# A change to a kernel

A Trainium2 kernel in Tile. Each change is traced through the code before it is run; then its result is given, and at the end why.

## The inputs

From the reference program:

~~~python
D_MODEL = 2048
BATCH = 1
SEQ = 256
DEPTH = 1
HEAD_DIM = 128
NORM_EPS = 1e-6
SB_HEADS = 8
SB_WIDTH = SB_HEADS * HEAD_DIM
SB_BLOCK = 128
CONV_WIDTH = 1024
CONV_KERNEL = 31
SGU_WIDTH = 1024
SGU_GROUPS = 8
SGU_CHUNK = 128
DIL_PATTERNS = ((128, 1), (512, 4), (2048, 16))
DIL_NGROUPS = 3
DIL_SLOTS = 8
DIL_WIDTH = DIL_SLOTS * HEAD_DIM
DIL_BLOCK = 128
N_BRANCH = 4
BRANCH_WIDTH = 1024
IN_SIZES = (SB_WIDTH, SB_WIDTH, SB_WIDTH, SB_WIDTH,
            CONV_WIDTH, CONV_WIDTH, CONV_WIDTH,
            SGU_WIDTH, SGU_WIDTH, SGU_WIDTH,
            DIL_NGROUPS * DIL_WIDTH, DIL_NGROUPS * DIL_WIDTH,
            DIL_WIDTH, DIL_WIDTH)
IN_WIDTH = 18432
kernel_name = "hybrid_sb_conv_sgu_dilated_block"
_first_inputs = setup_inputs
_narrow_inputs = setup_inputs
~~~

The reference program's inputs, by name, type and shape:

~~~text
x: float32 [1, 256, 2048]
norm_g: float32 [1, 2048]
w_in: float32 [1, 2048, 18432]
conv_w: float32 [1, 31, 1024]
conv_b: float32 [1, 1024]
conv_ln_g: float32 [1, 1024]
conv_ln_b: float32 [1, 1024]
sgu_ln_g: float32 [1, 1024]
sgu_ln_b: float32 [1, 1024]
sgu_w: float32 [1, 8, 128, 128]
sgu_b: float32 [1, 8, 128]
w_branch: float32 [1, 4, 1024, 2048]
w_gate: float32 [1, 2048, 8192]
b_gate: float32 [1, 8192]
w_out: float32 [1, 2048, 2048]
final_g: float32 [2048]
~~~

## The kernel

This version passes the check below.

~~~python
from contextlib import ExitStack
import numpy as np
import concourse.bass as bass
import concourse.tile as tile
from concourse import mybir
from concourse._compat import with_exitstack
F32 = mybir.dt.float32
F32R = mybir.dt.float32r
AF = mybir.ActivationFunctionType
ALU = mybir.AluOpType
AX = mybir.AxisListType
P = 128
S = 256
D = 2048
KD = D // P
BW = 1024
KB = BW // P
NH = 8
TAPS = 31
EPS = 1e-6
SCALE = 128 ** -0.5
NEG = -1.0e30
LOAD_AHEAD = 5
ADD_AHEAD = 4
SPLIT_AHEAD = 2
OFF = dict(a_q=0, a_k=1024, a_v=2048, a_g=3072, b_a=4096, b_b=5120, b_g=6144,
           c_u=7168, c_v=8192, c_g=9216, d_q=10240, d_k=13312, d_v=16384, d_g=17408)
BRANCH = dict(a=0, b=1, c=2, d=3)
def weight_plan():
    plan = []
    for n in ("b_a", "b_b", "b_g", "a_q", "a_k", "a_g", "c_u", "c_g", "d_g", "d_q", "d_k"):
        plan += [("in", OFF[n] // P + i) for i in range(24 if n in ("d_q", "d_k") else 8)]
    for n in ("d_v", "a_v", "c_v"):
        plan += [("inN", OFF[n] // 512 + c, q) for c in range(2) for q in range(4)]
    plan += [("gateN", g, q) for g in range(16) for q in range(4)]
    plan += [("brN", b, c, q) for b in range(4) for c in range(4) for q in range(2)]
    plan += [("out", c, q) for c in range(4) for q in range(4)]
    return plan
C_ID, C_ONE, C_SEL, C_NEGM, C_TRI = 0, 128, 256, 272, 656
C_K = 272
C_N = 784
V_NG, V_CW, V_CB, V_LG, V_LB = 0, 16, 264, 272, 280
V_N = 288
@with_exitstack
def hybrid_block(ctx: ExitStack, tc, w, x, xT, vec, bg, bgb, cst, dmask, sgu_wT, sgu_lg, sgu_lb, sgu_b, final_g, out):
    nc = tc.nc
    V, A, T = nc.vector, nc.scalar, nc.tensor
    cp = ctx.enter_context(tc.tile_pool(name="cst", bufs=1))
    big = ctx.enter_context(tc.tile_pool(name="big", bufs=1))
    s_p = ctx.enter_context(tc.tile_pool(name="s", bufs=4))
    ph_p = ctx.enter_context(tc.tile_pool(name="ph", bufs=2))
    v_p = ctx.enter_context(tc.tile_pool(name="v", bufs=1))
    st_p = ctx.enter_context(tc.tile_pool(name="st", bufs=6))
    hi_p = ctx.enter_context(tc.tile_pool(name="hi", bufs=3))
    lo_p = ctx.enter_context(tc.tile_pool(name="lo", bufs=3))
    ev_p = ctx.enter_context(tc.tile_pool(name="ev", bufs=2))
    qk_p = ctx.enter_context(tc.tile_pool(name="qk", bufs=4))
    so_p = ctx.enter_context(tc.tile_pool(name="so", bufs=5))
    sm2_p = ctx.enter_context(tc.tile_pool(name="ml", bufs=2))
    sm_p = ctx.enter_context(tc.tile_pool(name="sm", bufs=2))
    dr_p = ctx.enter_context(tc.tile_pool(name="dr", bufs=1, space=bass.MemoryType.DRAM))
    ps_x = ctx.enter_context(tc.tile_pool(name="psx", bufs=2, space=bass.MemoryType.PSUM))
    ps_n = ctx.enter_context(tc.tile_pool(name="psn", bufs=2, space=bass.MemoryType.PSUM))
    ps_t = ctx.enter_context(tc.tile_pool(name="pst", bufs=2, space=bass.MemoryType.PSUM))
    ps_s = ctx.enter_context(tc.tile_pool(name="pss", bufs=2, space=bass.MemoryType.PSUM))
    ctx.enter_context(tc.manual_schedule(engines={mybir.EngineType.PE, mybir.EngineType.Activation, mybir.EngineType.DVE, mybir.EngineType.SP}))
    index = {e: n for n, e in enumerate(weight_plan())}
    used = set()
    def split(hi, lo, src):
        A.activation(hi, src, AF.Copy)
        V.tensor_sub(lo, src, hi.bitcast(F32))
    def new_hi():
        return hi_p.tile([P, 2048], F32R, tag="hi", name="hi")
    def new_lo():
        return lo_p.tile([P, 2048], F32R, tag="lo", name="lo")
    def load(expect):
        used.add(expect)
        st = st_p.tile([P, 2048], F32, tag="st", name="st")
        nc.sync.dma_start(st[:], w[index[expect]])
        return st
    class Job:
        def __init__(self, src, mm, plus=None, post=None, keep=None, split=None, prev=None, size=1.0):
            self.src, self.mm, self.plus, self.post, self.keep, self.split = src, mm, plus, post, keep, split
            self.prev, self.size, self.cut = prev, size, False
        def do_load(self):
            src = self.src
            self.st = None if src is None else src() if callable(src) else load(src)
            self.other = load(self.plus) if self.plus is not None else None
            if self.keep is not None:
                self.keep(self.st)
        def do_add(self):
            if self.other is not None:
                if self.prev is not None and not self.prev.cut:
                    self.prev.do_lo()
                V.tensor_add(self.st[:], self.st[:], self.other[:])
        def do_hi(self):
            if self.split is None:
                self.hl = new_hi()[:], new_lo()[:]
                A.activation(self.hl[0], self.st[:], AF.Copy)
        def do_lo(self):
            if self.split is not None:
                if not self.cut:
                    self.hl = self.split(self.st)
            elif not self.cut:
                V.tensor_sub(self.hl[1], self.st[:], self.hl[0].bitcast(F32))
            self.cut = True
    prog, queue, calls = [], [], {}
    now, mains = [0], [0]
    def later(n, fn):
        t, left = now[0], n
        while left > 0 and t + 1 < len(prog):
            t += 1
            left -= prog[t].size
        calls.setdefault(max(t, now[0] + 1), []).append(fn)
    def when(ready, fn):
        if ready():
            fn()
        else:
            later(0.5, lambda: when(ready, fn))
    def step(n=1):
        for _ in range(min(n, len(queue))):
            prog.append(queue.pop(0))
    def put(job):
        prog.append(job)
        mains[0] += 1
        if mains[0] % 2 == 0:
            step()
    def run():
        n = len(prog)
        stages = ((LOAD_AHEAD, "do_load"), (SPLIT_AHEAD, "do_hi"), (ADD_AHEAD, "do_add"), (SPLIT_AHEAD, "do_lo"))
        begun = [0] * len(stages)
        while now[0] < n:
            t = now[0]
            for k, (ahead, name) in enumerate(stages):
                while begun[k] < min(n, t + ahead + 1):
                    getattr(prog[begun[k]], name)()
                    begun[k] += 1
            job = prog[t]
            job.mm(*job.hl)
            if job.post is not None:
                job.post()
            for fn in calls.pop(t, ()):
                fn()
            now[0] += 1
        while calls:
            for fn in calls.pop(now[0], ()):
                fn()
            now[0] += 1
    vec_sb = cp.tile([P, V_N], F32, name="vec_sb")
    nc.scalar.dma_start(vec_sb[:, 0:V_CW], vec[:, 0:V_CW])
    cst_sb = cp.tile([P, C_K], F32, name="cst_sb")
    warm = sm_p.tile([P, 2], F32, tag="rc", bufs=1, name="warm")
    nc.gpsimd.memset(warm[:], 1.0)
    A.activation(warm[:], warm[:], AF.Copy)
    ident = cst_sb[:, C_ID:C_ID + P]
    ones = cst_sb[:, C_ONE:C_ONE + P]
    def phase(name, dtype=F32):
        return ph_p.tile([P, 2048], dtype, tag="ph", name=name)
    def rsqrt(dst, src, n, shape):
        w = shape[1]
        sc = (so_p.tile([P, 2, w], F32, tag="so", name="rs") if w == S else
              ev_p.tile([P, 2, w], F32, tag=f"rs{w}", bufs=1, name="rs"))
        vp, sq = sc[:, 0, :], sc[:, 1, :]
        V.tensor_scalar(vp, src, 1.0 / n, EPS, op0=ALU.mult, op1=ALU.add)
        A.activation(sq, vp, AF.Sqrt)
        V.reciprocal(dst, sq)
        if shape[1] == 1:
            V.scalar_tensor_tensor(sq, dst, vp, dst, op0=ALU.mult, op1=ALU.mult)
        else:
            V.tensor_mul(sq, dst, dst)
            V.tensor_mul(sq, sq, vp)
        V.tensor_scalar(sq, sq, -0.5, 1.5, op0=ALU.mult, op1=ALU.add)
        V.tensor_mul(dst, dst, sq)
    xt = [phase(f"xt{i}")[:].rearrange("p (k t) -> p k t", k=KB) for i in range(2)]
    xuh = [s_p.tile([P, KB, S], F32R, tag="s", name=f"xuh{i}") for i in range(2)]
    xul = [s_p.tile([P, KB, S], F32R, tag="s", name=f"xul{i}") for i in range(2)]
    xhl = big.tile([P, KD, 2 * S], F32R, tag="xhl", name="xhl")
    rstd = sm_p.tile([P, S], F32, tag="mean", bufs=1, name="rstd")
    rstd_n = cp.tile([P, 2], F32, name="rstd_n")
    def load_x(k, n):
        nc.sync.dma_start(xt[k // 8][:, k % 8:k % 8 + n, :], xT[:, k:k + n, :])
    def norm_g(k):
        return vec_sb[:, V_NG + k:V_NG + k + 1]
    def split_x(k):
        h, l = xuh[k // 8][:, k % 8, :], xul[k // 8][:, k % 8, :]
        A.activation(h, xt[k // 8][:, k % 8, :], AF.Copy, scale=norm_g(k))
        V.scalar_tensor_tensor(l, xt[k // 8][:, k % 8, :], norm_g(k), h.bitcast(F32), op0=ALU.mult, op1=ALU.subtract)
    def h_squares():
        box["red"], rd2 = (so_p.tile([P, 2, S], F32, tag="so", name=n) for n in ("red", "rd2"))
        red = box["red"]
        for q in range(4):
            part = st_p.tile([P, 4, S], F32, tag="st", name="xsq")[:]
            A.activation(part, xt[q // 2][:, 4 * (q % 2):4 * (q % 2) + 4, :], AF.Square)
            V.tensor_reduce((red if q < 2 else rd2)[:, q % 2, :], part.rearrange("p k t -> p t k"),
                            axis=AX.X, op=ALU.add)
        V.tensor_add(red[:], red[:], rd2[:])
    def h_rms():
        red = box["red"]
        pst = ps_s.tile([P, 512], F32, tag="s", name="pst")
        T.matmul(pst[:, :S], ones, red[:, 0, :], start=True, stop=False)
        T.matmul(pst[:, :S], ones, red[:, 1, :], start=False, stop=True)
        rsqrt(rstd[:], pst[:, :S], float(D), [P, S])
    def h_split(q):
        for k in range(4 * q, 4 * q + 4):
            xk = xt[k // 8][:, k % 8, :]
            V.scalar_tensor_tensor(xk, xk, norm_g(k), rstd[:], op0=ALU.mult, op1=ALU.mult)
        ks = slice(4 * q, 4 * q + 4)
        split(xhl[:, ks, 0:S], xhl[:, ks, S:2 * S], xt[q // 2][:, 4 * (q % 2):4 * (q % 2) + 4, :])
    def h_rstd():
        psn = ps_s.tile([P, 512], F32, tag="s", name="psn")
        for b in range(2):
            T.matmul(psn[:, b:b + 1], rstd[0:1, b * P:(b + 1) * P], ones[0:1, 0:1], start=True, stop=True)
        V.tensor_copy(rstd_n[:], psn[:, 0:2])
    box = {}
    def mm_t(ps, weights, rhs):
        hi, lo = weights
        for k in range(KD):
            o = k * P
            def full(start, stop):
                T.matmul(ps[:], hi[:, o:o + P], rhs[:, k, :], start=start, stop=stop)
            def half():
                T.matmul(ps[:, 0:S], lo[:, o:o + P], rhs[:, k, 0:S], start=False, stop=False)
            if k < KD - 1:
                full(k == 0, False)
                half()
            else:
                half()
                full(False, True)
    def ft(name, i):
        return ("in", OFF[name] // P + i)
    def proj_t(e0, e1, hook, funcs=(None, None)):
        box = {}
        def mm(j):
            def fn(hi, lo):
                if j == 0:
                    box["dst"] = qk_p.tile([P, 2, S], F32, tag="qk", name="dst")
                box["ps"] = ps_t.tile([P, 512], F32, tag="t", name="ps")
                mm_t(box["ps"], (hi, lo), xhl)
            return fn
        def post(j):
            def fn():
                dst, ps = box["dst"], box["ps"]
                bt = ev_p.tile([P, S], F32, tag="bt", name="bt")
                A.activation(bt[:], ps[:, S:2 * S], AF.Copy)
                V.tensor_add(dst[:, j, :], ps[:, 0:S], bt[:])
                if funcs[j] is not None:
                    later(1, lambda: A.activation(dst[:, j, :], dst[:, j, :], funcs[j]))
                if j:
                    hook(dst)
            return fn
        for j, e in enumerate((e0, e1)):
            put(Job(e, mm(j), post=post(j)))
    def mm_n(ps, weights, k0, lh, first, last, tbs=(0, 1)):
        hi, lo = weights
        for kk in range(4):
            o = kk * 512
            for tb in tbs:
                st = first and kk == 0
                sp = last and kk == 3
                T.matmul(ps[tb][:], lh(k0 + kk, 0, tb), hi[:, o:o + 512], start=st, stop=False)
                T.matmul(ps[tb][:], lh(k0 + kk, 0, tb), lo[:, o:o + 512], start=False, stop=False)
                T.matmul(ps[tb][:], lh(k0 + kk, 1, tb), hi[:, o:o + 512], start=False, stop=sp)
    def n_banks(i, name):
        pool, tag = ((ps_n, "n"), (ps_t, "t"))[i % 2]
        return [pool.tile([P, 512], F32, tag=tag, name=name) for _ in range(2)]
    def x_lh(k, part, tb):
        return xhl[:, k, part * S + tb * P:part * S + (tb + 1) * P]
    def xu_lh(k, part, tb):
        return (xul if part else xuh)[k // 8][:, k % 8, tb * P:(tb + 1) * P]
    def first_job(q, expect, mm):
        def src():
            used.add(expect)
            st = st_p.tile([P, 2048], F32, tag="st", name="st")
            pieces = (4, 2, 1, 1)[q]
            n = 2048 // pieces
            for c in range(pieces):
                nc.sync.dma_start(st[:, c * n:(c + 1) * n], w[index[expect]][:, c * n:(c + 1) * n])
                if q == 0 and c < 2:
                    load_x(2 * c, 2)
                if q == 1:
                    load_x(4 + 4 * c, 4)
                if q == 2:
                    load_x(12, 4)
            return st
        def cut(st):
            n = 512 if q == 0 else 1024
            hi, lo = new_hi()[:], new_lo()[:]
            for o in range(0, 2048, n):
                for k in range(n // 512):
                    split_x(4 * q + o // 512 + k)
                split(hi[:, o:o + n], lo[:, o:o + n], st[:, o:o + n])
            return hi, lo
        return Job(src, mm, split=cut)
    sx = {}
    def make_sx():
        def pair(name):
            t = st_p.tile([P, 2, KB, P], F32, tag="st", name=name)
            return t[:, 0], t[:, 1]
        def quarter(q, k0, t0):
            V.tensor_add(q, xhl[:, k0:k0 + KB, t0:t0 + P].bitcast(F32), xhl[:, k0:k0 + KB, S + t0:S + t0 + P].bitcast(F32))
        def put(name, src):
            t = s_p.tile([P, 2, KB, P], F32R, tag="s", name=name)
            split(t[:, 0], t[:, 1], src)
            sx[name] = t
        def s1():
            a21, a22 = box["a21"], box["s1"] = pair("a2")
            quarter(a21, 0, P)
            quarter(a22, KB, P)
            V.tensor_sub(a22, a21, a22)
            put("s1", a22)
        def s2():
            a11, _ = box["a11"], box["a12"] = pair("a1")
            quarter(a11, 0, 0)
            V.tensor_sub(box["s1"], box["s1"], a11)
            put("s2", box["s1"])
        def s3():
            V.tensor_sub(box["a11"], box["a11"], box["a21"])
            put("s3", box["a11"])
        def n4():
            quarter(box["a12"], KB, 0)
            V.tensor_add(box["a12"], box["a12"], box["s1"])
            put("n4", box["a12"])
        for i, fn in enumerate((s1, s2, s3, n4)):
            later(i + 1, fn)
    def x_part(name):
        if name in ("a11", "a12", "a22"):
            k0, t0 = (0 if name == "a11" else KB), (P if name == "a22" else 0)
            return lambda k, part: xhl[:, k0 + k, part * S + t0:part * S + t0 + P]
        return lambda k, part: sx[name][:, part, k, :]
    def group(expect, sink, bias=None):
        box, ts, bs = {}, {}, {}
        def tile_of(c, h, j):
            return expect(c, 2 * h + j)
        def keep(name):
            t = box[name[1]] = so_p.tile([P, 512], F32, tag="so", name=name[1])
            A.activation(t[:], box[name[0]][:], AF.Copy)
        def done(tb, c, op, a, b, t):
            if op is not None:
                op(box[t][:], box[a][:], box[b][:])
            sink(tb, c, box[t], op is not None)
        def half(acc, name, j, src, plus=None, first=False, post=None, keep=None, prev=None):
            def mm(hi, lo):
                lh = x_part(name)
                if first and j == 0:
                    pool, tag = (ps_x, "x") if acc == "X" else (ps_n, "n")
                    ps = box[acc] = pool.tile([P, 512], F32, tag=tag, name=acc)
                    if bias is not None and acc != "Y":
                        r = bias + (8 if acc == "Z" else 0)
                        T.matmul(ps[:], sel[:, r:r + 1].to_broadcast([P, P]), bgr[:], start=True, stop=False)
                ps = box[acc]
                fresh = first and j == 0 and (bias is None or acc == "Y")
                for kk in range(4):
                    k, o = 4 * j + kk, kk * 512
                    for i, (part, w_) in enumerate(((0, hi), (0, lo), (1, hi))):
                        T.matmul(ps[:], lh(k, part), w_[:, o:o + 512], start=fresh and kk == i == 0,
                                 stop=j == 1 and kk == 3 and i == 2, skip_group_check=not first)
            return Job(src, mm, plus=plus, post=post if j else None, keep=keep, prev=prev, size=0.5)
        def held(j):
            return lambda: ts[j]
        V_ = V
        p1 = [half("X", "a11", j, tile_of(0, 0, j), first=True, keep=lambda st, j=j: ts.__setitem__(j, st),
                   post=lambda: keep(("X", "p1"))) for j in range(2)]
        p2 = [half("Y", "a12", j, tile_of(0, 1, j), first=True,
                   post=lambda: done(0, 0, V_.tensor_add, "Y", "p1", "p1")) for j in range(2)]
        p5 = [half("Z", "s1", j, held(j), plus=tile_of(1, 0, j), first=True, prev=p1[j],
                   post=lambda: keep(("Z", "p5"))) for j in range(2)]
        p6 = [half("X", "s2", j, held(j), plus=tile_of(1, 1, j), prev=p5[j],
                   post=lambda: keep(("X", "u2"))) for j in range(2)]
        p3 = [half("Z", "n4", j, tile_of(1, 1, j),
                   post=lambda: done(0, 1, V_.tensor_sub, "Z", "u2", "u2")) for j in range(2)]
        p7 = [half("X", "s3", j, tile_of(1, 0, j), plus=tile_of(1, 1, j),
                   post=lambda: done(1, 1, V_.tensor_sub, "p5", "X", "p5")) for j in range(2)]
        p4 = [half("X", "a22", j, held(j), plus=tile_of(0, 1, j), prev=p6[j],
                   post=lambda: done(1, 0, None, "X", "X", "X")) for j in range(2)]
        return p1 + p2 + p5 + p6 + p3 + p7 + p4
    g_dr = dr_p.tile([4, 2, P, D], F32, name="g_dr")
    y_dr = {b: dr_p.tile([P, KB, S], F32, name=f"y_dr_{b}") for b in BRANCH}
    m_dr = dr_p.tile([2, P, D], F32, name="m_dr")
    bgr = cp.tile([P, 512], F32R, name="bgr")
    sel = cp.tile([P, 16], F32R, name="sel")
    def gate_bias_load():
        b0, b1 = box["b0"], box["b1"] = [so_p.tile([P, 512], F32, tag="so", name=f"b{i}") for i in range(2)]
        nc.gpsimd.dma_start(b0[:], bg[0])
        nc.gpsimd.dma_start(b1[:], bg[1])
    def gate_bias():
        b0, b1 = box["b0"], box["b1"]
        V.tensor_add(b0[:], b0[:], b1[:])
        A.activation(sel[:], cst_sb[:, C_SEL:C_SEL + 16], AF.Copy)
        A.activation(bgr[:], b0[:], AF.Copy)
        V.tensor_sub(bgr[32:64, :], b0[32:64, :], bgr[32:64, :].bitcast(F32))
    def gate_group(b, cc):
        bi = BRANCH[b]
        def sink(tb, c, t, in_sbuf):
            def fn():
                g = t if in_sbuf else so_p.tile([P, 512], F32, tag="so", name="g")
                A.activation(g[:], t[:], AF.Sigmoid)
                o = (2 * cc + c) * 512
                nc.scalar.dma_start(g_dr[bi, tb, :, o:o + 512], g[:])
                stored.add((b, 2 * cc + c, tb))
            later(1, fn)
        return group(lambda c, q: ("gateN", bi * 4 + 2 * cc + c, q), sink, bias=bi * 2 + cc)
    def gate_plain(b, c):
        bi, acc = BRANCH[b], {}
        def fetch():
            acc["b"] = sm2_p.tile([P, 512], F32, tag="ml", name="bgb")
            o = c * 512
            nc.gpsimd.dma_start(acc["b"][:], bgb[bi, :, o:o + 512].to_broadcast([P, 512]))
        def mm(q):
            def fn(hi, lo):
                if q == 0:
                    acc["ps"] = n_banks(1, "psg")
                mm_n(acc["ps"], (hi, lo), 4 * q, x_lh, q == 0, q == 3)
            return fn
        def out_g():
            for tb in range(2):
                g = so_p.tile([P, 512], F32, tag="so", name="g")
                V.tensor_add(g[:], acc["ps"][tb][:], acc["b"][:])
                later(1, lambda tb=tb, g=g: out_s(tb, g))
        def out_s(tb, g):
            A.activation(g[:], g[:], AF.Sigmoid)
            nc.scalar.dma_start(g_dr[bi, tb, :, c * 512:(c + 1) * 512], g[:])
            stored.add((b, c, tb))
        for q in range(4):
            put(Job(("gateN", bi * 4 + c, q), mm(q), keep=(lambda st: fetch()) if q == 0 else None,
                    post=out_g if q == 3 else None))
    def v_plain(name, func, lh=None, pairs=None, scale=None, jobs=None):
        acc = {}
        def mm(c, q):
            def fn(hi, lo):
                if q == 0:
                    acc[c] = pairs[c]() if pairs else n_banks(1, "psv")
                mm_n(acc[c], (hi, lo), 4 * q, lh or x_lh, q == 0, q == 3)
            return fn
        def out_v(c):
            for tb in range(2):
                t = so_p.tile([P, 512], F32, tag="so", name="v")
                A.activation(t[:], acc[c][tb][:], func, scale=rstd_n[:, tb:tb + 1] if scale else 1.0)
                nc.gpsimd.dma_start(v_dr[name][:, tb, c * 512:(c + 1) * 512], t[:])
                stored.add((name, c, tb))
        for c in range(2):
            for q in range(4):
                e = ("inN", OFF[name] // 512 + c, q)
                if jobs is not None and c == 0:
                    prog.append(jobs(q, e, mm(c, q)))
                else:
                    put(Job(e, mm(c, q), post=(lambda c=c: out_v(c)) if q == 3 and not scale else None))
        return out_v
    v_dr = {n: dr_p.tile([P, 2, BW], F32, name=f"v_dr_{n}") for n in ("d_v", "a_v", "c_v")}
    stored = set()
    def load_v(name, h0):
        assert all((name, c, tb) in stored for c in range(2) for tb in range(2)), name
        v = v_p.tile([P, 2, 2 * P], F32, tag="v", name="v")
        nc.gpsimd.dma_start(v[:], v_dr[name][:, :, h0 * P:(h0 + 2) * P])
        return v
    def put_y(b, h, n, src):
        nc.gpsimd.dma_start(y_dr[b][:, h:h + n, :], src)
        stored.update((b, "y", h + k) for k in range(n))
    def marker(fn):
        prog.append(Job(None, lambda: None, split=lambda st: (), post=fn, size=0.0))
    def job_y(b, yhl):
        job = Job(None, lambda: None, split=lambda st: (), size=0.0)
        def fetch_y():
            assert all((b, "y", k) in stored for k in range(KB)), b
            yf = box["yf"] = st_p.tile([P, 2048], F32, tag="st", name="yf")
            nc.gpsimd.dma_start(yf[:], y_dr[b][:].rearrange("p k t -> p (k t)"))
        def cut(st):
            yhl.extend(phase(n, F32R) for n in ("yh", "yl"))
            split(yhl[0][:], yhl[1][:], box["yf"][:])
            return ()
        job.do_add, job.split = fetch_y, cut
        return job
    def branch(b, first=False, sink=None):
        bi = BRANCH[b]
        yhl, gs, ms, acc = [], {}, {}, {}
        def y_lh(k, part, tb):
            o = k * S + tb * P
            return yhl[part][:, o:o + P]
        def fetch(c):
            o = c * 512
            for tb in range(2):
                assert (b, c, tb) in stored, (b, c, tb)
                gs[c, tb] = so_p.tile([P, 512], F32, tag="so", name="gl")
                nc.gpsimd.dma_start(gs[c, tb][:], g_dr[bi, tb, :, o:o + 512])
                if not first:
                    ms[c, tb] = sm2_p.tile([P, 512], F32, tag="ml", name="ml")
                    nc.gpsimd.dma_start(ms[c, tb][:], m_dr[tb, :, o:o + 512])
        def mm(c, q):
            def fn(hi, lo):
                if q == 0:
                    acc[c] = n_banks(c if sink else 1, "psy")
                    if c == 0:
                        fetch(0)
                mm_n(acc[c], (hi, lo), 4 * q, y_lh, q == 0, q == 1)
            return fn
        def post(c):
            def fn():
                o = c * 512
                for tb in range(2):
                    g = gs[c, tb]
                    V.tensor_mul(g[:], acc[c][tb][:], g[:])
                    if not first:
                        V.tensor_add(g[:], g[:], ms[c, tb][:])
                    if sink is None:
                        nc.gpsimd.dma_start(m_dr[tb, :, o:o + 512], g[:])
                    else:
                        sink(c, tb, g)
                if c < 3:
                    fetch(c + 1)
            return fn
        prog.append(job_y(b, yhl))
        for c in range(4):
            for q in range(2):
                put(Job(("brN", bi, c, q), mm(c, q), post=post(c) if q else None))
    def xu_banks(pool, tag):
        return lambda: [pool.tile([P, 512], F32, tag=tag, name="psv") for _ in range(2)]
    nc.gpsimd.dma_start(vec_sb[:, V_CW:], vec[:, V_CW:])
    d_out = v_plain("d_v", AF.Copy, xu_lh, (xu_banks(ps_n, "n"), xu_banks(ps_x, "x")), True, first_job)
    a_out = v_plain("a_v", AF.Copy, xu_lh, (xu_banks(ps_t, "t"), xu_banks(ps_n, "n")), True)
    at = {0: lambda: nc.sync.dma_start(cst_sb[:], cst[:, 0:C_K]), 3: h_squares, 5: lambda: (h_rms(), h_split(0)),
          6: lambda: h_split(1), 7: lambda: h_split(2), 8: lambda: h_split(3), 9: h_rstd,
          10: lambda: d_out(0), 11: lambda: d_out(1), 12: lambda: a_out(0), 13: gate_bias_load,
          15: lambda: later(1, lambda: (a_out(1), gate_bias()))}
    for i, fn in at.items():
        prog[i].post = fn
    taps = [(i, lag) for i in range(8) for lag in range(TAPS)]
    def conv(n):
        for _ in range(min(n, len(taps))):
            i, lag = taps.pop(0)
            t = V_CW + i * TAPS + TAPS - 1 - lag
            wc = vec_sb[:, t:t + 1]
            dst, src = box["cv"][:, i, lag:S], box["glu"][:, i, 0:S - lag]
            if lag == 0:
                V.tensor_scalar(dst, src, wc, vec_sb[:, V_CB + i:V_CB + i + 1], op0=ALU.mult, op1=ALU.add)
            else:
                V.scalar_tensor_tensor(dst, src, wc, dst, op0=ALU.mult, op1=ALU.add)
    def b_unit(i):
        def hook(ab):
            def fn():
                if i == 0:
                    box["glu"], box["cv"] = (s_p.tile([P, KB, S], F32, tag="s", name=n) for n in ("glu", "cv"))
                V.tensor_mul(box["glu"][:, i, :], ab[:, 0, :], ab[:, 1, :])
                conv(5)
            later(1, fn)
            later(2, lambda: conv(5))
        proj_t(ft("b_a", i), ft("b_b", i), hook, (None, AF.Sigmoid))
    for i in range(8):
        b_unit(i)
    def d_begin():
        ph = [phase(f"ph_d{i}")[:] for i in range(2)]
        box["dmv"], box["pT"] = ph[0][:, 0:1152], ph[0][:, 1152:1536]
        es = [(ph[0][:, 1536:1920], ph[1][:, 0:768]), (ph[1][:, 768:1152], ph[1][:, 1152:1920])]
        box["es"] = [[e.rearrange("p (g t) -> p g t", g=3) for e in pair] for pair in es]
        nc.gpsimd.dma_start(box["dmv"], dmask)
    prog[18].post = (lambda f: lambda: (f and f(), d_begin()))(prog[18].post)
    def d_head(h, pair):
        h2 = h % 2
        sm_box = {}
        def scores(g, qk):
            e0, e1 = box["es"][h2]
            dmv = box["dmv"]
            if g == 0:
                sm_box["sm"] = sm_p.tile([P, 16], F32, tag="sm", name="sm")
            sm = sm_box["sm"]
            s = ps_s.tile([P, 512], F32, tag="s", name="s")
            T.matmul(s[:, 0:P], qk[:, 0, 0:P], qk[:, 1, 0:P], start=True, stop=True)
            T.matmul(s[:, P:P + S], qk[:, 0, P:S], qk[:, 1, :], start=True, stop=True)
            V.tensor_tensor_reduce(e0[:, g, :], s[:, 0:P], dmv[:, g * P:(g + 1) * P], 1.0, -3.0e38,
                                   op0=ALU.add, op1=ALU.max, accum_out=sm[:, g:g + 1])
            V.tensor_tensor_reduce(e1[:, g, :], s[:, P:P + S], dmv[:, 384 + g * S:384 + (g + 1) * S], 1.0, -3.0e38,
                                   op0=ALU.add, op1=ALU.max, accum_out=sm[:, 3 + g:4 + g])
            if g == 2:
                V.tensor_reduce(sm[:, 6:8], sm[:, 0:6].rearrange("p (b g) -> p b g", b=2), axis=AX.X, op=ALU.max)
                V.tensor_scalar(sm[:, 8:10], sm[:, 6:8], -SCALE, None, op0=ALU.mult)
                for b, e in enumerate((e0, e1)):
                    A.activation(e, e, AF.Exp, bias=sm[:, 8 + b:9 + b], scale=SCALE, accum_out=sm[:, 10 + b:11 + b])
                later(1, softmax)
        def softmax():
            sm = sm_box["sm"]
            V.reciprocal(sm[:, 12:14], sm[:, 10:12])
            for b, e in enumerate(box["es"][h2]):
                V.tensor_add(e[:, 0, :], e[:, 0, :], e[:, 1, :])
                V.tensor_add(e[:, 0, :], e[:, 0, :], e[:, 2, :])
                V.tensor_scalar(e[:, 0, :], e[:, 0, :], sm[:, 12 + b:13 + b], None, op0=ALU.mult)
            later(1, transpose)
        def transpose():
            e0, e1 = box["es"][h2]
            pp = ps_s.tile([P, 512], F32, tag="s", name="pp")
            T.transpose(pp[:, 0:P], e0[:, 0, :], ident)
            T.transpose(pp[:, P:2 * P], e1[:, 0, 0:P], ident)
            T.transpose(pp[:, 2 * P:3 * P], e1[:, 0, P:S], ident)
            A.activation(box["pT"], pp[:, 0:384], AF.Copy)
            later(1, values)
        def values():
            pT, sg, vd = box["pT"], pair["sg"], pair["v"]
            o = ps_s.tile([P, 512], F32, tag="s", name="o")
            T.matmul(o[:, 0:S], vd[:, 0, h2 * P:(h2 + 1) * P], pT[:, 0:S], start=True, stop=False)
            T.matmul(o[:, P:S], vd[:, 1, h2 * P:(h2 + 1) * P], pT[:, S:384], start=False, stop=True)
            V.tensor_mul(sg[:, h2, :], o[:, 0:S], sg[:, h2, :])
            if h2:
                put_y("d", h - 1, 2, sg[:])
        for g in range(3):
            def hook(qk, g=g):
                later(1, lambda: scores(g, qk))
                if h2 == 0 and g == 1:
                    pair["v"] = load_v("d_v", h)
                conv(4)
                later(1, lambda: conv(4))
            proj_t(ft("d_q", 8 * g + h), ft("d_k", 8 * g + h), hook)
    def bc8(ap):
        return ap.unsqueeze(1).to_broadcast([P, KB, S])
    def chan_red(src):
        red = ev_p.tile([P, S], F32, tag="bt", name="red")
        V.tensor_reduce(red[:], src.rearrange("p c t -> p t c"), axis=AX.X, op=ALU.add)
        return red
    def chan_sum(red):
        ps = ps_s.tile([P, 512], F32, tag="s", name="pcs")
        T.matmul(ps[:, 0:S], ones, red[:], start=True, stop=True)
        return ps
    def conv_norm():
        conv(len(taps))
        red = chan_red(box["cv"][:])
        later(1, lambda: conv_norm2(red))
    def conv_norm2(red):
        cv = box["cv"]
        pm = chan_sum(red)
        mean = sm_p.tile([P, S], F32, tag="mean", bufs=1, name="mean")
        A.activation(mean[:], pm[:, 0:S], AF.Copy, scale=1.0 / BW)
        V.tensor_sub(cv[:], cv[:], bc8(mean[:]))
        csq = s_p.tile([P, KB, S], F32, tag="s", name="csq")
        A.activation(csq[:], cv[:], AF.Square)
        later(1, lambda: conv_norm_r(csq))
    def conv_norm_r(csq):
        red = chan_red(csq[:])
        later(1, lambda: conv_norm3(red))
    def conv_norm3(red):
        cv = box["cv"]
        pv = chan_sum(red)
        rs = sm_p.tile([P, S], F32, tag="mean", bufs=1, name="rs")
        rsqrt(rs[:], pv[:, 0:S], float(BW), [P, S])
        V.tensor_mul(cv[:], cv[:], bc8(rs[:]))
        for i in range(8):
            A.activation(cv[:, i, :], cv[:, i, :], AF.Silu, bias=vec_sb[:, V_LB + i:V_LB + i + 1],
                         scale=vec_sb[:, V_LG + i:V_LG + i + 1])
        put_y("b", 0, KB, cv[:])
        make_sx()
    for h0 in range(0, NH, 2):
        pair = {}
        def hook(sg, pair=pair, h0=h0):
            pair["sg"] = sg
            conv(4)
            later(1, (lambda: conv(4)) if h0 < 6 else conv_norm)
        proj_t(ft("d_g", h0), ft("d_g", h0 + 1), hook, (AF.Silu, AF.Silu))
        d_head(h0, pair)
        if h0 == 6:
            for b in "ba":
                queue += gate_group(b, 0) + gate_group(b, 1)
        d_head(h0 + 1, pair)
    def b_gate(i):
        def hook(bg):
            cn = qk_p.tile([P, 2, S], F32, tag="qk", name="cn")
            nc.gpsimd.dma_start(cn[:], y_dr["b"][:, i:i + 2, :])
            def fn():
                V.tensor_mul(bg[:], bg[:], cn[:])
                put_y("b", i, 2, bg[:])
            later(3, fn)
        proj_t(ft("b_g", i), ft("b_g", i + 1), hook, (AF.Silu, AF.Silu))
    for c in range(4):
        gate_plain("d", c)
    for i in range(0, 8, 2):
        b_gate(i)
    branch("d", first=True)
    def a_begin():
        ph, pr = phase("ph_a")[:], phase("pr_a", F32R)[:]
        box["negm"], tri = ph[:, 0:384], ph[:, 384:512]
        box["zm"], box["sp"] = (ph[:, 512 + 768 * i:1280 + 768 * i].rearrange("p (j t) -> p j t", j=2) for i in range(2))
        box["sph"], box["spl"] = (pr[:, 256 + 768 * i:1024 + 768 * i].rearrange("p (j t) -> p j t", j=2)
                                  for i in range(2))
        box["heads"] = (0, 0)
        box["tri_r"], box["ones_r"] = pr[:, 0:P], pr[:, P:2 * P]
        nc.gpsimd.dma_start(ph[:, 0:512], cst[:, C_NEGM:C_NEGM + 512])
        def fn():
            A.activation(box["tri_r"], tri, AF.Copy)
            A.activation(box["ones_r"], ones, AF.Copy)
        later(3, fn)
    marker(a_begin)
    def a_pair(h0):
        pair = {}
        def scores(j, qk):
            zm, sp = box["zm"], box["sp"]
            box["heads"] = (h0, 1) if j == 0 else None
            z = ps_s.tile([P, 512], F32, tag="s", name="z")
            T.matmul(z[:, 0:S], qk[:, 1, 0:P], qk[:, 0, :], start=True, stop=True)
            T.matmul(z[:, S:384], qk[:, 1, P:S], qk[:, 0, P:S], start=True, stop=True)
            V.scalar_tensor_tensor(zm[:, j, :], z[:, 0:384], SCALE, box["negm"], op0=ALU.mult, op1=ALU.add)
            if j:
                A.activation(sp, zm, AF.Abs)
                A.activation(sp, sp, AF.Exp, scale=-1.0)
                A.activation(sp, sp, AF.Ln, bias=1.0)
                later(1, softplus)
        def softplus():
            sp = box["sp"]
            pair["v"] = load_v("a_v", h0)
            V.scalar_tensor_tensor(sp, box["zm"], 0.0, sp, op0=ALU.max, op1=ALU.add)
            A.activation(box["sph"], sp, AF.Copy)
            later(1, rest)
        def rest():
            V.tensor_sub(box["spl"], box["sp"], box["sph"].bitcast(F32))
            later(1, sums)
        def sums():
            zm, sph, spl, tri_r, ones_r = (box[n] for n in ("zm", "sph", "spl", "tri_r", "ones_r"))
            cs = [ps_s.tile([P, 512], F32, tag="s", name="cc") for j in range(2)]
            for j, c in enumerate(cs):
                T.matmul(c[:, 0:384], tri_r, sph[:, j, :], start=True, stop=False)
                T.matmul(c[:, P:S], ones_r, sph[:, j, S:384], start=False, stop=False)
                T.matmul(c[:, P:S], ones_r, spl[:, j, S:384], start=False, stop=False)
                T.matmul(c[:, 0:384], tri_r, spl[:, j, :], start=False, stop=True)
            for j, c in enumerate(cs):
                V.tensor_sub(zm[:, j, :], zm[:, j, :], c[:, 0:384])
            A.activation(zm, zm, AF.Exp)
            later(1, values)
        def values():
            zm, va, sg = box["zm"], pair["v"], pair["sg"]
            o = ps_s.tile([P, 512], F32, tag="s", name="o")
            for j in range(2):
                T.matmul(o[:, j * S:(j + 1) * S], va[:, 0, j * P:(j + 1) * P], zm[:, j, 0:S],
                         start=True, stop=False)
                T.matmul(o[:, j * S + P:(j + 1) * S], va[:, 1, j * P:(j + 1) * P], zm[:, j, S:384],
                         start=False, stop=True)
            V.tensor_mul(sg[:], o[:].rearrange("p (j t) -> p j t", j=2), sg[:])
            put_y("a", h0, 2, sg[:])
            box["heads"] = (h0 + 2, 0)
        proj_t(ft("a_g", h0), ft("a_g", h0 + 1), lambda sg: pair.update(sg=sg), (AF.Silu, AF.Silu))
        for j in range(2):
            def hook(qk, j=j):
                later(1, lambda: when(lambda: box["heads"] == (h0, j), lambda: scores(j, qk)))
            proj_t(ft("a_q", h0 + j), ft("a_k", h0 + j), hook)
    for h0 in range(0, NH, 2):
        a_pair(h0)
    v_plain("c_v", AF.Gelu_apprx_tanh)
    branch("b")
    def c_begin():
        swb = box["swb"] = phase("swb")[:].rearrange("p (a h t) -> p a h t", a=2, h=NH)
        lgb = box["lgb"] = phase("lgb")[:].rearrange("p (a c) -> p a c", a=2)
        nc.gpsimd.dma_start(swb[:, 0], sgu_wT)
        nc.gpsimd.dma_start(swb[:, 1], sgu_b.unsqueeze(0).to_broadcast([P, NH, P]))
        nc.gpsimd.dma_start(lgb[:, 0], sgu_lg.to_broadcast([P, BW]))
        nc.gpsimd.dma_start(lgb[:, 1], sgu_lb.to_broadcast([P, BW]))
        nc.gpsimd.affine_select(swb[:, 0], swb[:, 0], pattern=[[0, NH], [1, P]], compare_op=ALU.is_ge, fill=0.0,
                                base=0, channel_multiplier=-1)
        assert all(("c_v", c, tb) in stored for c in range(2) for tb in range(2))
        vc = box["vc"] = st_p.tile([P, 2, BW], F32, tag="st", name="vc")
        nc.gpsimd.dma_start(vc[:], v_dr["c_v"][:])
        later(2, c_norm)
    def c_norm():
        vc, lgb = box["vc"], box["lgb"]
        mv = sm_p.tile([P, 2, 2], F32, tag="mv", bufs=1, name="mv")
        bst = sm_p.tile([P, 2, 2, 6], F32, tag="bst", bufs=1, name="bst")
        rc = sm_p.tile([P, 2], F32, tag="rc", bufs=1, name="rc")
        for tb in range(2):
            for c in range(2):
                V.bn_stats(bst[:, tb, c, :], vc[:, tb, c * 512:(c + 1) * 512])
            V.bn_aggr(mv[:, tb, :], bst[:, tb, :, :])
        rsqrt(rc[:], mv[:, :, 1], 1.0, [P, 2])
        def apply(tb):
            V.tensor_scalar(vc[:, tb, :], vc[:, tb, :], mv[:, tb, 0:1], rc[:, tb:tb + 1],
                            op0=ALU.subtract, op1=ALU.mult)
            V.tensor_mul(vc[:, tb, :], vc[:, tb, :], lgb[:, 0, :])
            V.tensor_add(vc[:, tb, :], vc[:, tb, :], lgb[:, 1, :])
            nc.gpsimd.dma_start(v_dr["c_v"][:, tb], vc[:, tb])
            stored.add(("c_norm", tb))
        for tb in range(2):
            later(tb + 1, lambda tb=tb: apply(tb))
    marker(c_begin)
    def c_unit(i):
        def mix(ug):
            assert ("c_norm", 1) in stored
            if i % 2 == 0:
                box["vn"] = load_v("c_v", i)
            def fn():
                vc, swb, i2 = box["vn"], box["swb"], i % 2
                pz = ps_s.tile([P, 512], F32, tag="s", name="pz")
                for tb in range(2):
                    T.matmul(pz[:, tb * P:(tb + 1) * P], vc[:, tb, i2 * P:(i2 + 1) * P], swb[:, 0, i, :],
                             start=True, stop=True)
                zt = ev_p.tile([P, 2, P], F32, tag="bt", name="zt")
                V.tensor_add(zt[:], pz[:, 0:S].rearrange("p (b t) -> p b t", b=2),
                             swb[:, 1, i, :].unsqueeze(1).to_broadcast([P, 2, P]))
                V.tensor_mul(ug[:, 0, :], ug[:, 0, :], zt[:].rearrange("p b t -> p (b t)"))
                V.tensor_mul(ug[:, 0, :], ug[:, 0, :], ug[:, 1, :])
                put_y("c", i, 1, ug[:, 0:1, :])
                box["mixed"] = i + 1
            later(1 if i % 2 else 3, fn)
        proj_t(ft("c_u", i), ft("c_g", i), lambda ug: later(3, lambda: when(lambda: i % 2 or box.get("mixed", 0) >= i, lambda: mix(ug))), (AF.Gelu_apprx_tanh, AF.Silu))
    for i in range(8):
        c_unit(i)
    for c in range(4):
        gate_plain("c", c)
    step(len(queue))
    branch("a")
    mh, ml, held = [], [], {}
    def turn(c):
        if c == 0:
            mh.extend(s_p.tile([P, KB, S], F32R, tag="s", name=f"mh{i}") for i in range(2))
            ml.extend(s_p.tile([P, KB, S], F32R, tag="s", name=f"ml{i}") for i in range(2))
        for f0 in (0, 2):
            pt = ps_t.tile([P, 512], F32, tag="t", name="pt")
            for f in range(2):
                for tb in range(2):
                    o = f * S + tb * P
                    T.transpose(pt[:, o:o + P], held[c, tb][:, (f0 + f) * P:(f0 + f + 1) * P], ident)
            ks = slice(4 * (c % 2) + f0, 4 * (c % 2) + f0 + 2)
            src = pt[:].rearrange("p (f t) -> p f t", f=2)
            A.activation(mh[c // 2][:, ks, :], src, AF.Copy)
            V.tensor_sub(ml[c // 2][:, ks, :], src, mh[c // 2][:, ks, :].bitcast(F32))
    def sink_c(c, tb, g):
        held[c, tb] = g
        if tb:
            later(2, lambda: turn(c))
    branch("c", sink=sink_c)
    def out_begin():
        box["fg"] = st_p.tile([P, D], F32, tag="st", name="fg")
        nc.gpsimd.dma_start(box["fg"][:], final_g.to_broadcast([P, D]))
        box["r"] = [phase(f"r{i}") for i in range(2)]
        box["ss"] = sm_p.tile([P, 2, 4], F32, tag="ss", bufs=1, name="ss")
        box["wh"] = big.tile([P, 4, 2048], F32R, tag="xhl", name="wh")
        sq1 = sm_p.tile([P, 2], F32, tag="rc", bufs=1, name="sq1")
        A.activation(sq1[:], ones[:, 0:2], AF.Sqrt)
    def m_lh(k, part, tb):
        return (ml if part else mh)[k // 8][:, k % 8, tb * P:(tb + 1) * P]
    def finish(c, ps, tb):
        r, ss, fg = box["r"], box["ss"], box["fg"]
        cs = slice(c * 512, (c + 1) * 512)
        xr = qk_p.tile([P, 512], F32, tag="qk", name="xr")
        nc.gpsimd.dma_start(xr[:], x[tb * P:(tb + 1) * P, cs])
        V.tensor_add(xr[:], ps[tb][:], xr[:])
        sq = so_p.tile([P, 512], F32, tag="so", name="sq")
        A.activation(sq[:], xr[:], AF.Square, accum_out=ss[:, tb, c:c + 1])
        V.tensor_mul(r[tb][:, cs], xr[:], fg[:, cs])
    def store(tb):
        r, ss = box["r"], box["ss"]
        sr = sm_p.tile([P, 1], F32, tag="sr", bufs=2, name="sr")
        V.tensor_reduce(sr[:], ss[:, tb, :], axis=AX.X, op=ALU.add)
        rf = sm_p.tile([P, 1], F32, tag="rf", bufs=2, name="rf")
        rsqrt(rf[:], sr[:], float(D), [P, 1])
        for c in range(4):
            cs = slice(c * 512, (c + 1) * 512)
            if c == 3:
                A.activation(r[tb][:, cs], r[tb][:, cs], AF.Copy, scale=rf[:])
            else:
                V.tensor_scalar(r[tb][:, cs], r[tb][:, cs], rf[:], None, op0=ALU.mult)
            (nc.scalar if c % 2 else nc.sync).dma_start(out[tb * P:(tb + 1) * P, cs], r[tb][:, cs])
    acc, wts = {}, {}
    def out_mm(c, q):
        def fn(hi, lo):
            if q == 0:
                acc[c] = n_banks(c, "pso")
            mm_n(acc[c], (hi, lo), 4 * q, m_lh, q == 0, q == 3)
        return fn
    def last_split(q):
        def fn(st):
            hi, lo = box["wh"][:, q, :], (new_lo() if q < 2 else new_hi())[:]
            split(hi, lo, st[:])
            wts[q] = hi, lo
            return hi, lo
        return fn
    def last_mm(tb, q):
        def fn(*hl):
            if tb == q == 0:
                acc[3] = n_banks(1, "pso")
            mm_n(acc[3], wts[q], 4 * q, m_lh, q == 0, q == 3, tbs=(tb,))
        return fn
    for c in range(3):
        for q in range(4):
            prog.append(Job(("out", c, q), out_mm(c, q)))
        prog[-1].post = lambda c=c: [finish(c, acc[c], tb) for tb in range(2)]
    prog[-12].post = out_begin
    for tb in range(2):
        for q in range(4):
            prog.append(Job(("out", 3, q), last_mm(0, q), split=last_split(q)) if tb == 0 else
                        Job(None, last_mm(1, q), split=lambda st: ()))
        prog[-1].post = lambda tb=tb: (finish(3, acc[3], tb), store(tb))
    run()
    assert len(used) == len(index)
def _layouts(i):
    f = np.float32
    w_in, w_gate, w_br, w_out = (np.asarray(i[n])[0] for n in ("w_in", "w_gate", "w_branch", "w_out"))
    plan = weight_plan()
    w = np.empty((len(plan), P, 2048), f)
    for n, e in enumerate(plan):
        if e[0] == "in":
            m = w_in
            w[n] = m[:, e[1] * P:(e[1] + 1) * P].reshape(KD, P, P).transpose(1, 0, 2).reshape(P, 2048)
        else:
            m = {"inN": w_in, "gateN": w_gate, "out": w_out}[e[0]] if e[0] != "brN" else w_br[e[1]]
            c, q = e[-2:]
            m = m[q * 512:(q + 1) * 512, c * 512:(c + 1) * 512]
            w[n] = m.reshape(4, P, 512).transpose(1, 0, 2).reshape(P, 2048)
    x = np.ascontiguousarray(np.asarray(i["x"])[0])
    xT = np.ascontiguousarray(x.T.reshape(KD, P, S).transpose(1, 0, 2))
    def col(a, n):
        return np.asarray(a).reshape(n, P).T
    vec = np.concatenate([
        col(i["norm_g"], 16),
        np.asarray(i["conv_w"])[0].reshape(TAPS, KB, P).transpose(2, 1, 0).reshape(P, KB * TAPS),
        col(i["conv_b"], 8), col(i["conv_ln_g"], 8), col(i["conv_ln_b"], 8)], axis=1).astype(f, copy=False)
    r = np.arange(P)
    s, q = r[:, None], np.arange(S)[None, :]
    negm = np.concatenate([np.where(s < q, 0.0, NEG), np.where(s + P < q[:, P:], 0.0, NEG)], axis=1)
    sel = (r[:, None] == np.arange(16)) | (r[:, None] == np.arange(16) + 32)
    cst = np.concatenate([np.eye(P), np.ones((P, P)), sel, negm, r[:, None] >= r[None, :]], axis=1).astype(f)
    bg = np.zeros((2, P, 512), f)
    b_gate = np.asarray(i["b_gate"])[0].reshape(8, 2, 512)
    for o in (0, 32):
        bg[0, o:o + 8] = bg[0, o + 8:o + 16] = b_gate[:, 0]
        bg[1, o + 8:o + 16] = b_gate[:, 1]
    dm = []
    for t0, n in ((0, P), (P, S)):
        rel = (r[:, None] + t0) - np.arange(n)[None, :]
        for window, dil in ((128, 1), (512, 4), (2048, 16)):
            dm.append(np.where((rel >= 0) & (rel <= window) & (rel % dil == 0), 0.0, NEG))
    dmask = np.concatenate(dm, axis=1).astype(f)
    return dict(
        w=w, x=x, xT=xT, vec=np.ascontiguousarray(vec), bg=bg, bgb=np.asarray(i["b_gate"], f).reshape(4, 1, D), cst=np.ascontiguousarray(cst), dmask=dmask,
        sgu_wT=np.ascontiguousarray(np.asarray(i["sgu_w"])[0].transpose(2, 0, 1)),
        sgu_lg=np.asarray(i["sgu_ln_g"]).reshape(1, BW), sgu_lb=np.asarray(i["sgu_ln_b"]).reshape(1, BW),
        sgu_b=np.asarray(i["sgu_b"])[0], final_g=np.asarray(i["final_g"]).reshape(1, D))
def kernel(**inputs):
    import concourse.bacc as _bacc
    from concourse.bass_utils import run_bass_kernel_spmd as _run
    nc = _bacc.Bacc("TRN2", target_bir_lowering=False, num_devices=1)
    arrays, args = {}, []
    for name, a in _layouts(inputs).items():
        a = np.ascontiguousarray(a)
        arrays[f"in_{name}_dram"] = a
        args.append(nc.dram_tensor(f"in_{name}_dram", a.shape, mybir.dt.from_np(a.dtype), kind="ExternalInput").ap())
    args.append(nc.dram_tensor("out_0_dram", (S, D), F32, kind="ExternalOutput").ap())
    with tile.TileContext(nc, schedule_with_timeline_sim=True) as tc:
        hybrid_block(tc, *args)
    r = _run(nc, [arrays], core_ids=[0])
    return r.results[0]["out_0_dram"].reshape(1, S, D)
~~~

## The check

Each version is built for the chip and then run in the instruction-level simulator with its race detector on. The run must end, and the outputs must be finite and agree with the reference within bounds. A version can fail by a data race, a semaphore race, a deadlock, NaN or inf, wrong values, a read of memory that it has not written, or a refusal by the build. The simulator fills memory that was never written with NaN and refuses most reads of bytes that still belong to an earlier tile. Tile gives a tile its slot at its first write; tiles of one tag take their slots in the order in which the code first writes them, while other ready work may be reordered; a deadlock over slots is found when the kernel is built.

## Change 1, to the kernel above

~~~diff
--- before.py
+++ after.py
@@ -20,8 +20,9 @@
 EPS = 1e-6
 SCALE = 128 ** -0.5
 NEG = -1.0e30
+Y_AHEAD = 2
 LOAD_AHEAD = 5
-ADD_AHEAD = 4
+ADD_AHEAD = 3
 SPLIT_AHEAD = 2
 OFF = dict(a_q=0, a_k=1024, a_v=2048, a_g=3072, b_a=4096, b_b=5120, b_g=6144,
            c_u=7168, c_v=8192, c_g=9216, d_q=10240, d_k=13312, d_v=16384, d_g=17408)
@@ -320,7 +321,7 @@
             quarter(box["a12"], KB, 0)
             V.tensor_add(box["a12"], box["a12"], box["s1"])
             put("n4", box["a12"])
-        for i, fn in enumerate((s1, s2, s3, n4)):
+        for i, fn in enumerate((s1, s2, n4, s3)):
             later(i + 1, fn)
     def x_part(name):
         if name in ("a11", "a12", "a22"):
@@ -463,14 +464,16 @@
             assert all((b, "y", k) in stored for k in range(KB)), b
             yf = box["yf"] = st_p.tile([P, 2048], F32, tag="st", name="yf")
             nc.gpsimd.dma_start(yf[:], y_dr[b][:].rearrange("p k t -> p (k t)"))
-        def cut(st):
+        def round_y():
             yhl.extend(phase(n, F32R) for n in ("yh", "yl"))
-            split(yhl[0][:], yhl[1][:], box["yf"][:])
-            return ()
-        job.do_add, job.split = fetch_y, cut
+            A.activation(yhl[0][:], box["yf"][:], AF.Copy)
+            job.hl = ()
+        def rest_y():
+            V.tensor_sub(yhl[1][:], box["yf"][:], yhl[0][:].bitcast(F32))
+        job.do_load, job.do_hi, job.do_lo, job.do_add = fetch_y, round_y, rest_y, lambda: None
         return job
     def branch(b, first=False, sink=None):
-        bi = BRANCH[b]
+        bi, alone = BRANCH[b], not queue
         yhl, gs, ms, acc = [], {}, {}, {}
         def y_lh(k, part, tb):
             o = k * S + tb * P
@@ -487,7 +490,7 @@
         def mm(c, q):
             def fn(hi, lo):
                 if q == 0:
-                    acc[c] = n_banks(c if sink else 1, "psy")
+                    acc[c] = n_banks(c if alone else 1, "psy")
                     if c == 0:
                         fetch(0)
                 mm_n(acc[c], (hi, lo), 4 * q, y_lh, q == 0, q == 1)
@@ -507,7 +510,7 @@
                 if c < 3:
                     fetch(c + 1)
             return fn
-        prog.append(job_y(b, yhl))
+        prog.insert(len(prog) - Y_AHEAD, job_y(b, yhl))
         for c in range(4):
             for q in range(2):
                 put(Job(("brN", bi, c, q), mm(c, q), post=post(c) if q else None))
@@ -628,10 +631,10 @@
         V.tensor_sub(cv[:], cv[:], bc8(mean[:]))
         csq = s_p.tile([P, KB, S], F32, tag="s", name="csq")
         A.activation(csq[:], cv[:], AF.Square)
-        later(1, lambda: conv_norm_r(csq))
+        later(2, lambda: conv_norm_r(csq))
     def conv_norm_r(csq):
         red = chan_red(csq[:])
-        later(1, lambda: conv_norm3(red))
+        later(2, lambda: conv_norm3(red))
     def conv_norm3(red):
         cv = box["cv"]
         pv = chan_sum(red)
@@ -651,10 +654,9 @@
             later(1, (lambda: conv(4)) if h0 < 6 else conv_norm)
         proj_t(ft("d_g", h0), ft("d_g", h0 + 1), hook, (AF.Silu, AF.Silu))
         d_head(h0, pair)
-        if h0 == 6:
-            for b in "ba":
-                queue += gate_group(b, 0) + gate_group(b, 1)
         d_head(h0 + 1, pair)
+    for b in "ba":
+        queue += gate_group(b, 0) + gate_group(b, 1)
     def b_gate(i):
         def hook(bg):
             cn = qk_p.tile([P, 2, S], F32, tag="qk", name="cn")
@@ -737,7 +739,6 @@
     for h0 in range(0, NH, 2):
         a_pair(h0)
     v_plain("c_v", AF.Gelu_apprx_tanh)
-    branch("b")
     def c_begin():
         swb = box["swb"] = phase("swb")[:].rearrange("p (a h t) -> p a h t", a=2, h=NH)
         lgb = box["lgb"] = phase("lgb")[:].rearrange("p (a c) -> p a c", a=2)
@@ -793,10 +794,13 @@
         proj_t(ft("c_u", i), ft("c_g", i), lambda ug: later(3, lambda: when(lambda: i % 2 or box.get("mixed", 0) >= i, lambda: mix(ug))), (AF.Gelu_apprx_tanh, AF.Silu))
     for i in range(8):
         c_unit(i)
-    for c in range(4):
-        gate_plain("c", c)
+    gate_plain("c", 0)
+    gate_plain("c", 1)
+    branch("b")
+    gate_plain("c", 2)
     step(len(queue))
     branch("a")
+    gate_plain("c", 3)
     mh, ml, held = [], [], {}
     def turn(c):
         if c == 0:
~~~

### Trace

1. Hunks in order.
- Constants: `Y_AHEAD = 2` is new; `ADD_AHEAD` goes from 4 to 3 (st slots, V order).
- `make_sx`: n4 runs before s3 (tags s and st).
- `job_y`: `fetch_y` becomes `do_load`, with separate `round_y` and `rest_y` (tags st and ph).
- `branch`: `alone` picks the banks (psn/pst), and `job_y` is inserted two jobs early.
- `conv_norm`: two delays of 2 (tag bt, csq).
- Queue fill moves after `d_head(7)`. `branch("b")` moves after gates c0 and c1; gate c3 moves after `branch("a")` (tags ml, so, t, n).

2. ADD_AHEAD. In trip t the order is load(t+5), hi(t+2), add(t+3), lo(t+2). Does an add overwrite a held tile too early? The closest pair is p5[j] to p6[j], two queue entries apart. When add(k) runs, hi and lo through k-1 or k-2 have been emitted: p5[j] is at k-2 or earlier, its lo was emitted in an earlier trip, and `self.prev.cut` is true. The job's own hi comes one trip after its add. Order holds.

3. st slots (6). At add(k), live tiles are st(k-1), st(k), other(k) and two held: 5. With vc: `c_begin` runs with H31 (p2[1]) just before it, and the jobs after M are 0a, 0b, H32, 1a, 1b, H33. vc is written after loads through 1b. `c_norm` runs in trip 0b after lo(1a), leaving 1b, vc and two held: 4. add(H33) sees 1b, other, vc and two held: 5. Fits.

4. `make_sx`. s2 leaves `box["s1"]` as the s2 value. n4 reads `box["a12"]` and `box["s1"]`; s3 reads a11 and a21. Neither writes what the other reads, so the swap keeps values. Timing from the second d_g job T0: conv_norm +1, norm2 +2, norm_r +4, norm3 +6, then s1, s2, n4, s3 at +7 to +10. The queue is filled after T0+12, so every `sx[name]` exists before its matmul. Four s slots: glu, cv and csq have their last use emitted by `put_y`, before s1.

5. red under tag bt (2 slots) now lives over two projection posts. Each post's bt is read by its own `V.tensor_add`, so the second slot recycles from the free slots. No wait points back at `chan_sum`.

6. `job_y` mechanics. `run` calls the four names through `getattr`; all are replaced. `job.hl = ()` is set in `round_y`, and mm takes no arguments. Size 0.0 leaves `later` counts alone. yhl is filled before the first brN matmul. Is y complete at the early fetch? d's last values and b's `put_y` lie many jobs back. c's last mix is followed by gates c0 and c1, branch b, gate c2, branch a. The assertions hold.

7. Queue arithmetic: 56 entries, one per two mains. Mains before branch b: 16+8+8+24+8+16+8 = 88, so 44 pops. Gates b occupy the first 28 entries, so they are stored. Branch b and gate c2 add 12 mains: 50 pops. `step` appends the last six: p3, p7, p4 of group (a,1). Chunks 2 and 3 of a are stored before `fetch(2)` at branch a's post(1).

8. ph slots (2). May swb and lgb be written before a_pair(6) ends? After its last qk job T come H, q0, q1, H, q2, q3, H, q0, q1, H, q2, q3, H, marker. scores lands at q0, softplus q1, rest q2, sums q3, values at the second q0; the marker is five jobs later. c_v is stored by the q3 post. Closed.

9. ph for branch b. After c_unit(7): H, q0, q1, H, q2, q3, H, q0, q1, H, q2, J, q3, H. mix(6) and mix(7) both emit at the first q2, 6 first, since it was appended earlier. `round_y` is emitted in trip J-2, the last H before J: later. For branch a, J sits between p7[1] and p4[0], after branch b. For branch c, J-2 is q0 of gate c3, after a's last matmul.

10. yf slot, worst case branch a: the fetch is in trip H49. After that trip's lo, live tiles are p7[0] st, p7[1] st and other, two held, yf: 6 of 6. V instructions that free earlier tiles need only loads ordered before yf. Fits exactly, without a cycle.

11. PSUM. The queue is non-empty for branches d and b, so they keep tag t while Y and Z use n. For branch a the queue is empty; c=0 takes n. Z's last read is emitted at p3[1] (entry 51), so the two n tiles come free. Gate c3 takes t after branch a's c=3 read. Branch c alternates as before. No cycle.

12. ml slots (2), a new overlap. Gate c2's `fetch` runs at load, trip b21, five jobs ahead (b21, H, b30, b31, H, q0). Order of first writes: ms2 pair, bgb, ms3[0], ms3[1]. bgb stays until gate c2's `out_g`, after post(3). Is that a deadlock? post(2) frees two slots: bgb and ms3[0] take them. ms3[1] waits. post(3) at tb=0 needs only gs[3,0] and ms3[0], both issued before ms3[1]; its `V.tensor_add` frees ms3[0]'s slot. ms3[1] then lands and tb=1 proceeds. bgb itself waits on post(2) tb=0, whose inputs were issued at b11. It serialises, but moves.

13. Gate c3 against branch a: bgb is requested in trip a11. It waits for post(1) tb=0; afterwards each pair runs through one slot: ms2[1] after post(2) tb=0, ms3[0] after tb=1, ms3[1] after post(3) tb=0. yf of branch c (trip a21) is first read in the trip of gate c3 q0. V needs nothing queued behind the blocked DMA before freeing the slot. No cycle.

14. so slots (5). After gate c1: g0, g1, then H43 = p1[1] keeps p1, then gs two: 5. `out_s` follows. At b01: two g being stored, two new gs, p1: 5. After gate c2: g0, g1, p5, u2: 4. At a00: p5's sink ran at entry 55, gs two, then one new g. Gate c3 into branch c: 2+2. Fits.

15. m_dr is still written first by d, then updated by b, a; the sum order is unchanged. `used` still covers every plan entry. No new tile shape or tag adds space.

16. Weighing. No value-changing fault and no missing producer was found. The riskiest new access is ms3[1] with bgb holding an ml slot; it closes by `V.tensor_add(g[:], g[:], ms[c, tb][:])` at tb=0, which frees the slot first. A full st count of 6 is the second risk. The forecast is a pass, with remaining doubt on slot deadlock.

Verdict before the run: it passes the check (chance of passing: 85 in 100).

### Result

The version passed the check.

## Why change 1 passed

A near version deadlocked:

~~~text
DeadlockException: Deadlock detected!
Tile bgb_4744 (needed by I-4745, InstDMACopy from kernel.py::408) is waiting for a slot of tag 'ml' of pool 'ml' (bufs=2); all of that tag's slots are held by bgb_4319, bgb_4552.
Tile v_6460 (needed by I-6461, InstDMACopy from kernel.py::454) is waiting for a slot of tag 'v' (without tag= or offset=, a tile's tag is its name) of pool 'v' (bufs=1); all of that tag's slots are held by v_4020.
Tile a1_4361 (needed by I-4362, InstTensorTensor from kernel.py::301) is waiting for a slot of tag 'st' of pool 'st' (bufs=6); all of that tag's slots are held by a2_4229, st_3978, st_4135, st_4243, st_4263, st_4317.
[cut]
~~~

From that version to this one:

~~~diff
--- before.py
+++ after.py
@@ -323,5 +323,5 @@
             put("n4", box["a12"])
         for i, fn in enumerate((s1, s2, n4, s3)):
-            later(2 * i + 2, fn)
+            later(i + 1, fn)
     def x_part(name):
         if name in ("a11", "a12", "a22"):
@@ -655,8 +655,7 @@
         proj_t(ft("d_g", h0), ft("d_g", h0 + 1), hook, (AF.Silu, AF.Silu))
         d_head(h0, pair)
-        if h0 == 6:
-            for b in "ba":
-                queue += gate_group(b, 0) + gate_group(b, 1)
         d_head(h0 + 1, pair)
+    for b in "ba":
+        queue += gate_group(b, 0) + gate_group(b, 1)
     def b_gate(i):
         def hook(bg):
~~~

The deciding rule comes from the message: pool `st` has 6 slots. By the code, DVE is under `manual_schedule`, so a later `V` op cannot pass a blocked one.

The riskiest place is `a12`/`a11` in `make_sx`, which take an `st` slot while loads run five jobs ahead. Call the second `d_g` job of h0 = 6 T0; `make_sx` is then called at T0+6.

Here `later(i + 1, fn)` puts s1, s2, n4, s3 at +7, +8, +9, +10. The queue is filled after +12, so the first half job is +15, loaded in trip +10. At s2, the loads of +11, +12 and +13 plus `a2` and `a1` make 5 slots. Up to s3 the count stays 5.

In the near version the half jobs sit at +9, +12 and +15. `later(2 * i + 2, fn)` puts s1 at +8 and, half jobs counting 0.5, s2 at +11. By then the held tiles of +9 and +12, the loads of +14, +15 and +16, and `a2` fill all 6. `a1` is a seventh. The `V.tensor_sub` that would release +14 is emitted one trip later, behind s2's blocked `tensor_add`.

That matches `a1_4361` and its six holders: two `st` older than `a2_4229`, three newer. The `bgb` and `v` waits are likely consequences. Either edit alone: not run.

On a chip. No chip run of this version is shown, and a pass in the simulator leaves that open.

The trace in hindsight. Step 4 came nearest: its offsets +7 to +10 and the fill after +12 are right and are exactly what protects the kernel. It spent them on `sx` existing in time and on the four `s` slots. Neither it nor step 3 counted the `a2` and `a1` tiles in `st`, so the risk the near run exposes was not closed.

Step 8 is false in one count: "the marker is five jobs later". Five jobs lie between; the marker is the sixth entry. Order holds.

Step 16 ranked `ms3[1]` first; the build settles that doubt and step 10's full count of 6.

To carry over. When a change moves queued jobs or delayed calls, recount each shared tag's slots at every in-order vector write that takes one, including held tiles and temporaries from `later` calls.
